# A change to a kernel

A Trainium2 kernel in raw Bass. Each change is traced through the code before it is run; then its result is given, and at the end why.

## The inputs

From the reference program:

~~~python
D_MODEL = 1024
BATCH = 1
SEQ = 512
DEPTH = 1
D_MIX = D_MODEL
ATTN_HEAD_DIM = 64
ATTN_HEADS = (D_MIX // 2) // ATTN_HEAD_DIM
ATTN_KV_HEADS = 2
ATTN_WIDTH = ATTN_HEADS * ATTN_HEAD_DIM
ATTN_KV_WIDTH = ATTN_KV_HEADS * ATTN_HEAD_DIM
WINDOW = 128
BLOCK = 128
ROPE_THETA = 10000.0
GLA_HEADS = 4
GLA_WIDTH = D_MIX - ATTN_WIDTH
GLA_DV = GLA_WIDTH // GLA_HEADS
GLA_DK = GLA_DV // 2
GLA_QK_WIDTH = GLA_HEADS * GLA_DK
GLA_GATE_RANK = 16
GLA_GATE_TAU = 16.0
GLA_CHUNK = 64
D_FF = 2816
PLE_DIM = 256
EPS = 1e-6
IN_SIZES = (ATTN_WIDTH, ATTN_KV_WIDTH, ATTN_KV_WIDTH,
            GLA_QK_WIDTH, GLA_QK_WIDTH, GLA_WIDTH, GLA_GATE_RANK, GLA_WIDTH)
D_IN = sum(IN_SIZES)
DEPTH_2 = 2
CHUNK = 64
Q_BLOCK = 128
ROPE_THETA_2 = 500000.0
ROPE_FRACTION = 4
NORM_EPS = 1e-6
N_MIXERS = 2
DIFF_HEAD_DIM = 64
DIFF_HEADS = D_MODEL // (2 * DIFF_HEAD_DIM)
DIFF_V_DIM = 2 * DIFF_HEAD_DIM
DSA_HEAD_DIM = 64
DSA_HEADS = D_MODEL // DSA_HEAD_DIM
DSA_Q_RANK = D_MODEL // 4
def setup_inputs(seed=0):
    out = dict(first_inputs(seed))
    for name, value in second_inputs(seed + 1).items():
        if name != "x":
            out[name + "_2"] = value
    return out
def setup_inputs(seed=0):
    import zlib
    import numpy as np
    out = dict(_drawn_inputs(seed))
    spreads = {}
    factors = {'q_norm': 7.131,
     'k_norm': 6.378,
     'attn_sinks': 7.237,
     'gla_b_gate': 2.745,
     'ple_gate_norm': 4.716,
     'norm_mix_2': 2.681,
     'norm_mlp_2': 2.733,
     'diff_q_norm_2': 5.074,
     'diff_k_norm_2': 5.011,
     'diff_lam_k1_2': 6.801,
     'diff_subln_2': 4.07,
     'dsa_cq_norm_2': 7.723,
     'dsa_q_norm_2': 8.0,
     'dsa_k_norm_2': 8.0}
    for name, (base, spread) in spreads.items():
        noise = np.random.default_rng([zlib.crc32(name.encode()), seed]).standard_normal(out[name].shape)
        drawn = base * np.exp(spread * noise) if base else spread * noise
        out[name] = __import__('jax').numpy.asarray(drawn.astype(out[name].dtype))
    for name, factor in factors.items():
        out[name] = (out[name] * factor).astype(out[name].dtype)
    return out
~~~

## The kernel

This version passes the check below. Parts that the changes do not touch are left out, as marked.

~~~python
from contextlib import ExitStack
import math
import numpy as np
import concourse.bass as bass
from concourse import mybir
F32 = mybir.dt.float32
F32R = mybir.dt.float32r
BF16 = mybir.dt.bfloat16
I32 = mybir.dt.int32
U8 = mybir.dt.uint8
ALU = mybir.AluOpType
ACT = mybir.ActivationFunctionType
# ... lines 13 to 18 left out
BC = 256
# ... lines 20 to 76 left out
def plan():
    at, n = {}, 0
    for name, groups, per in (("ffn1", GROUPS1, 2), ("mix", None, 10), ("wout1", None, 4), ("ffn2", GROUPS1, 2),
                              ("gate", None, 4), ("diff", None, 12), ("wout2", None, 4),
                              ("mlp0", GROUPS2, 1), ("dsa", None, 12), ("wout3", None, 4),
# ... lines 82 to 96 left out
def program(nc, io, out):
    at = plan()
    NB = at["end"]
    ctx = ExitStack()
    with ctx:
# ... lines 102 to 104 left out
        def sem(name):
            if name not in sems:
                sems[name] = ctx.enter_context(nc.semaphore(name))
            return sems[name]
        x_res = sb("x_res", [P, KT, S])
        w_raw = sb("w_raw", [P, 2, KT * BC])
        w_hi = sb("w_hi", [P, 2, KT * BC], F32R)
        w_lo = sb("w_lo", [P, 2, KT * BC], F32R)
# ... lines 113 to 179 left out
        def wait_lo(e, c, j=0):
            e.wait_ge(sem("lo_done"), 2 * j + (c + 1))
        def load(e, c, j, src, nk=KT, cols=BC):
            if c >= 2 or not isinstance(j, int):
                e.wait_ge(sem("lo_done"), 2 * j + (c - 1))
            dst = w_raw[:, c % 2, :].rearrange("p (k f) -> p k f", f=BC)[:, 0:nk, 0:cols]
            e.dma_start(dst, src).then_inc(sem(f"landed{c % 2}"), 16)
        def used(c):
            if c == at["dsa"] + 3:
                return 2 * 2 * BC
            return KT * BC
        def hi(e, c, j=0):
            if c >= NB:
                return
            e.wait_ge(sem(f"landed{c % 2}"), 16 * j + 16 * (c // 2 + 1))
# ... lines 195 to 197 left out
            e.activation(w_hi[:, c % 2, 0:n], w_raw[:, c % 2, 0:n], ACT.Copy).then_inc(sem("hi_done"), 1)
        def lo(e, c, j=0):
            if c >= NB:
                return
            e.wait_ge(sem("hi_done"), 2 * j + (c + 1))
            n = used(c)
            e.tensor_tensor(w_lo[:, c % 2, 0:n], w_raw[:, c % 2, 0:n], w_hi[:, c % 2, 0:n].bitcast(F32),
                            ALU.subtract).then_inc(sem("lo_done"), 1)
# ... lines 206 to 292 left out
        def _(sp):
# ... lines 294 to 380 left out
            def load_proj():
                c = at["proj"]
                sp.wait_ge(sem("lo_done"), c - 1)
                sp.dma_start(w_raw[:, c % 2, :].rearrange("p (k f) -> p k f", k=2),
                             rows(io["ple_w_proj"][0], 0, 2)).then_inc(sem(f"landed{c % 2}"), 16)
# ... lines 386 to 417 left out
            c, v = at["dsa"], rows(io["dsa_w_in_2"][0], 0, KT)
            k0, v0 = 256, 1280
            def load2(c, w, cols):
                sp.wait_ge(sem("lo_done"), c - 1)
                sp.dma_start(w_raw[:, c % 2, 0:2 * cols].rearrange("p (k f) -> p k f", k=2),
                             rows(w, 0, 2)).then_inc(sem(f"landed{c % 2}"), 16)
# ... lines 424 to 463 left out
        def _(pe):
# ... lines 465 to 474 left out
            def wtile(c, k, m, width=P):
                at0 = k * BC + m * P
                return w_hi[:, c % 2, at0:at0 + width], w_lo[:, c % 2, at0:at0 + width]
# ... lines 478 to 488 left out
            def tok_part(c, m, width, per_bank, after=None, a=(xg_hi, xg_lo), mid=None):
                for t in range(NT):
                    dst = two(c, m + t // per_bank)[:, (t % per_bank) * width:(t % per_bank + 1) * width]
                    ts = slice(t * P, (t + 1) * P)
# ... lines 493 to 613 left out
            def a1_scores(u):
# ... lines 615 to 624 left out
                for b in range(2):
                    n = 2 * (u % 2) + b
                    for half in range(2):
                        hs = slice(HD * half, HD * half + HD)
# ... lines 629 to 661 left out
            def gla_diagonal(hp):
                for I in range(NT):
                    for half in range(2):
                        hs, at0 = slice(HD * half, HD * half + HD), slice(I * P, (I + 1) * P)
# ... lines 666 to 677 left out
            def gla_level(l):
                pe.wait_ge(sem("gla_k"), FORMED.index(l) + 1)
                pe.wait_ge(sem("gla_q"), (2, 4, 5, 7, 8, 9, 10)[FORMED.index(l)])
                for hp in range(2):
                    for I in range(NT):
                        for half in range(2):
                            hs, q0 = slice(HD * half, HD * half + HD), (hp * NT + I) * HD
# ... lines 685 to 687 left out
            def gla_cross(dst, hp, J, dq, qmat, q0, slot):
                for half in range(2):
                    hs, at0 = slice(HD * half, HD * half + HD), (J + dq) * P - q0
# ... lines 691 to 765 left out
            def embed(g):
                if g == 0:
# ... lines 768 to 770 left out
                    for t in range(KT):
                        if t >= 4:
                            pe.wait_ge(sem("emb_copied"), t - 3)
                        for k in range(2):
                            wt = slice(k * D + t * P, k * D + (t + 1) * P)
                            last = mm3(emb_bank(t), (w_hi[:, c % 2, wt], w_lo[:, c % 2, wt]),
# ... lines 777 to 820 left out
            def pairs_attention(name, dsa):
                units = MASK_UNITS if dsa else PAIR_UNITS
                def scores(u):
# ... lines 824 to 827 left out
                    if dsa:
# ... lines 829 to 834 left out
                    for cc in range(2):
                        hs = slice(HD * cc, HD * cc + HD)
                        mm(bank[2 * (u % 2) + cc][:, 0:w], q2[hs, g, n * P:(n + 1) * P], k2[hs, g, 0:w], True, False)
                    for cc in range(2):
                        dst = bank[2 * (u % 2) + cc]
                        if dsa and n:
# ... lines 841 to 844 left out
                def transposes(u):
                    g, n = units[u]
                    pe.wait_ge(*use(name, "_prob", u + 1))
                    if dsa:
# ... lines 849 to 861 left out
                def values(u):
# ... lines 863 to 866 left out
                    for J in range(n + 1):
                        for cc in range(2 if dsa else 1):
                            if dsa:
# ... lines 870 to 895 left out
            c = at["dsa"]
            def dots(n, heads):
                for hh in heads:
# ... lines 899 to 905 left out
                    hs = slice(HD * (hh % 2), HD * (hh % 2) + HD)
                    mm(bank[6 + u % 2][:, 0:(n + 1) * P], qi[hs, hh // 2, n * P:(n + 1) * P],
                       ki[hs, 0:(n + 1) * P]).then_inc(sem("dots"), 1)
            def up(c, n_tiles, width, after=None):
                begin(c)
                pe.wait_ge(*use("cq", "_out", 2))
                for t in range(n_tiles):
                    if t >= 2:
                        pe.wait_ge(sem("up_copied"), (0 if n_tiles == 4 else 3) + t - 1)
                    for k in range(2):
                        wt = slice(k * width + t * P, k * width + (t + 1) * P)
                        last = mm3(pair_bank(c, t), (w_hi[:, c % 2, wt], w_lo[:, c % 2, wt]),
# ... lines 918 to 995 left out
        def _(act):
# ... lines 997 to 1215 left out
            def pairs_attention(name, dsa):
                units = MASK_UNITS if dsa else PAIR_UNITS
# ... lines 1218 to 1226 left out
                def ptc(u):
# ... lines 1228 to 1231 left out
                    if dsa:
# ... lines 1233 to 1236 left out
                def out_tile(g):
                    act.wait_ge(*use(name, "_pv", 4 * (g + 1)))
                    if dsa:
# ... lines 1240 to 1255 left out
                if not dsa:
# ... lines 1257 to 1263 left out
            c = at["dsa"]
# ... lines 1265 to 1331 left out
        def _(dve):
# ... lines 1333 to 1345 left out
            def fin(p, t):
                dve.wait_ge(sem("xg_hi_done"), 8 * p + t + 1)
                stt(xg(p)[1][:, t, :], x_res[:, t, :], ngain(p, t), xg(p)[0][:, t, :].bitcast(F32),
                    ALU.mult, ALU.subtract).then_inc(sem("xg_done"), 1)
# ... lines 1350 to 1365 left out
            def residual(c, i, scale, p_next):
# ... lines 1367 to 1374 left out
                lo(dve, c + 2 + i)
            hcount, scount = [0], [0]
            def ffn(name, groups, p, gated, scale, p_next, between=None, before_down=None):
                hid_hi, hid_lo = hidden(p)
                stats(p)
                for g, tiles in enumerate(groups):
                    c, h0, s0 = at[name, g, "up"], hcount[0], scount[0]
                    hcount[0] += tiles // 2
                    def gated_pair(j, first=False):
                        evac_scaled(c, buf_a, j)
                        lo(dve, c + 2, j)
# ... lines 1386 to 1390 left out
                        tt(hid_lo[:, bass.ds(2 * j, 2), :], buf_d[:], hid_hi[:, bass.ds(2 * j, 2), :].bitcast(F32),
                           ALU.subtract).then_inc(sem("h_done"), 1)
                        lo(dve, c + 3, j)
                    def square_pair(j, first=False):
                        if first:
                            lo(dve, c + 2, j)
                        for s_ in range(2):
# ... lines 1398 to 1402 left out
                            tt(hid_lo[:, ht, :], buf_d[:], hid_hi[:, ht, :].bitcast(F32),
                               ALU.subtract).then_inc(sem("h_done"), 1)
                            if s_ or not first:
                                lo(dve, c + 2 + s_, j)
# ... lines 1407 to 1422 left out
            def gn_rsqrt(name):
# ... lines 1424 to 1429 left out
                tt(rs_lo[:], rs_wide, rs_hi[:].bitcast(F32), ALU.subtract).then_inc(use(name, "_rs")[0], 1)
# ... lines 1431 to 1445 left out
            def gq_rope(part):
                tiles = GN["gq"]["tiles"]
                for i in part:
# ... lines 1449 to 1461 left out
            def gn_split(name, dhi, dlo, rsqrt=True):
# ... lines 1463 to 1466 left out
                for i, (z, o, idx, g) in enumerate(tiles):
# ... lines 1468 to 1472 left out
                    tt(dlo[:, o, :], scaled(name, i), dhi[:, o, :].bitcast(F32), ALU.subtract).then_inc(use(name, "_out")[0], 1)
# ... lines 1474 to 1477 left out
            def angles(k):
# ... lines 1479 to 1484 left out
                for _ in range(3):
                    part = few_bits(left)
                    link(stt(r, turns, -part, src, ALU.mult, ALU.add))
                    left, src = left - part, r
# ... lines 1489 to 1492 left out
            def setup(g):
                if g == 1:
                    dve.wait_ge(sem("lam_exp"), 1)
                    link(ts(no_sinks, bank[6][:, 8:16], -1024.0, None, ALU.mult))
                    link(tt(gcol[:, 4:5], sm[:, 75:76], sm[:, 74:75], ALU.subtract))
# ... lines 1498 to 1518 left out
            for t in range(KT):
# ... lines 1520 to 1523 left out
                if t == 3:
                    lo(dve, 0)
            fin(0, KT - 1)
            lo(dve, 1)
# ... lines 1528 to 1531 left out
            for i in range(2):
                evac_scaled(c + i, aq[:, 2 * i:2 * i + 2, :])
                lo(dve, c + 2 + i)
# ... lines 1535 to 1539 left out
            lo(dve, c + 4)
            dve.wait_ge(sem("pe_blk"), c + 4)
            tt(glr, two(c + 3, 0)[0:16, :], rstd[0:16, :], ALU.mult).then_inc(sem("evac"), 1)
            lo(dve, c + 5)
# ... lines 1544 to 1546 left out
            lo(dve, c + 6)
# ... lines 1548 to 1556 left out
            link(tt(buf_b[:], buf_b[:], buf_c[:], ALU.subtract))
# ... lines 1558 to 1564 left out
            lo(dve, c + 7)
# ... lines 1566 to 1568 left out
            def gla_args(l):
                b = blocks(cum, l)
                ref = b[:, :, 0, LEVELS[l] - 1:LEVELS[l]].to_broadcast([P, S // LEVELS[l], LEVELS[l]])
                tt(blocks(flat(kl[l]), l)[:, :, 0, :], ref, b[:, :, 0, :], ALU.subtract)
                tt(odd(ql[l], l), b[:, :, 1, :], ref, ALU.subtract).then_inc(sem("gla_d"), 1)
# ... lines 1574 to 1586 left out
            lo(dve, c + 8)
# ... lines 1588 to 1593 left out
            lo(dve, c + 9)
            tt(gkx.rearrange("p m (t s) -> p (m t) s", s=P), c4.rearrange("p m t s -> p (m t) s")[:, :, P - 1:P].to_broadcast([P, 2 * NT, P]),
               c4.rearrange("p m t s -> p (m t) s"), ALU.subtract).then_inc(sem("gla_d"), 1)
# ... lines 1597 to 1607 left out
            def a1_max(h):
# ... lines 1609 to 1616 left out
                tt(sm[:, so + 12:so + 16].rearrange("p (a b) -> p a b", b=2), low, sink, ALU.subtract).then_inc(sem("a1_m"), 1)
# ... lines 1618 to 1624 left out
            def a1_lo(t):
                dve.wait_ge(sem("a1_hi"), t + 1)
                tt(h_lo[:, t, :], bank[6 + t % 2], h_hi[:, t, :].bitcast(F32), ALU.subtract).then_inc(sem("a1_out"), 1)
            for i in range(2):
                evac_scaled(c + 8 + i, gog[:, 2 * i:2 * i + 2, :])
                lo(dve, c + 10 + i)
# ... lines 1631 to 1685 left out
            def p_split():
                dve.wait_ge(sem("p_hi"), 1)
                dve.tensor_tensor(p_lo[:], psum[:, 6:8, :], p_hi[:].bitcast(F32), ALU.subtract).then_inc(sem("p_lo"), 1)
            def embed(g):
                if g == 0:
                    lo(dve, at["proj"] + 2)
# ... lines 1692 to 1703 left out
            for i in range(4):
# ... lines 1705 to 1710 left out
                lo(dve, c + 2 + i)
# ... lines 1712 to 1716 left out
            for i in range(4):
                evac_scaled(c + i, q2[:, 2 * i:2 * i + 2, :])
                lo(dve, c + 2 + i)
            gn_rsqrt("dq")
            dve.wait_ge(sem("tables"), 2)
            for i in range(4):
                evac_scaled(c + 4 + i, k2[:, 2 * i:2 * i + 2, :])
                lo(dve, c + 6 + i)
# ... lines 1725 to 1729 left out
            for i in range(4):
                evac_tok(c + 8 + i, v2, i * BC)
                lo(dve, c + 10 + i)
# ... lines 1733 to 1736 left out
            def pairs_attention(name, dsa, between=None):
                units = MASK_UNITS if dsa else PAIR_UNITS
# ... lines 1739 to 1743 left out
                def norm(u):
# ... lines 1745 to 1748 left out
                    if dsa:
# ... lines 1750 to 1758 left out
                def out_tile(g):
                    dve.wait_ge(*use(name, "_hi", g + 1))
                    n, g0 = g // 2, 4 * (g % 2)
                    part = slice(n * P, (n + 1) * P)
                    tt(h2_lo[:, g0:g0 + 4, part], bank[6 + g % 2].rearrange("p (a q) -> p a q", q=P),
                       h2_hi[:, g0:g0 + 4, part].bitcast(F32), ALU.subtract).then_inc(use(name, "_oc")[0], 1)
                smax(0)
                smax(1)
                for u, (g, n) in enumerate(units):
                    norm(u)
                    if u + 2 < len(units):
                        smax(u + 2)
                    if dsa and u % NT == 1 and u > NT:
                        out_tile(u // NT - 1)
                    if between:
                        between(u)
                if dsa:
                    out_tile(KT - 1)
            pairs_attention("a2", False)
            gn_split("sub", h2_hi, h2_lo)
            for i in range(4):
                residual(at["wout2"], i, 1.0, 5)
            ffn("mlp0", GROUPS2, 5, False, 1.0, 6)
            c = at["dsa"]
            rs_clear()
            stats(6)
            def index_sum(n, between=None):
                w = (n + 1) * P
                sc = index_score[n][:, 0:w]
                for hh in range(8):
                    u = 8 * (n - 1) + hh
                    dve.wait_ge(sem("dot_relu"), u + 1)
                    if hh == 0:
                        ts(sc, buf_c[:, u % 2, 0:w], widx[:, n, 0:1], None, ALU.mult).then_inc(sem("dot_acc"), 1)
                    else:
                        dve.wait_ge(sem("dot_acc"), u)
                        stt(sc, buf_c[:, u % 2, 0:w], widx[:, n, hh:hh + 1], sc, ALU.mult, ALU.add).then_inc(sem("dot_acc"), 1)
                    if between:
                        between(hh)
                dve.wait_ge(sem("dot_acc"), 8 * n)
                link(tt(sc[:, n * P:], sc[:, n * P:], chunk_mask, ALU.add))
            def take(n, part):
                sc = index_score[n][:, 0:(n + 1) * P]
                for j in part:
                    turn = (n - 1) * (TOPK // 8) + j + 1
                    dve.max(top8, sc).then_inc(sem("top8"), 1)
                    dve.wait_ge(sem("top8"), turn)
                    dve.match_replace(sc, top8, sc, -3e38).then_inc(sem("taken"), 1)
                    dve.wait_ge(sem("taken"), turn)
            def mask(n):
                ts(kmask[:, n - 1, 0:(n + 1) * P], index_score[n][:, 0:(n + 1) * P], -2e38, -BIG, ALU.is_gt,
                   ALU.mult).then_inc(sem("kmask_done"), 1)
            evac_scaled(c, cq)
            lo(dve, c + 2)
            evac_scaled(c + 1, k2[:, 0:2, :])
            gn_rsqrt("cq")
            lo(dve, c + 3)
            gn_split("cq", cq_hi, cq_lo, rsqrt=False)
            evac_scaled(c + 2, kw.unsqueeze(1), ms=(0,))
            lo(dve, c + 4)
            gn_rsqrt("kx")
            lo(dve, c + 5)
            gn_scale("kx", 0)
            dve.wait_ge(sem("widx_t"), 1)
            dve.tensor_scalar(widx, bank[7].rearrange("p (n f) -> p n f", f=P)[:, :, HD:HD + 8],
                              (8 ** -0.5) * (HD ** -0.5), None, ALU.mult).then_inc(sem("widx_read"), 1)
            rope(PACK["qi"])
            rope(PACK["kx"])
            evac_scaled(c + 4, k2[:, 2:4, :])
            lo(dve, c + 6)
            index_sum(1)
            take(1, range(0, 4))
            evac_scaled(c + 5, k2[:, 4:6, :])
            lo(dve, c + 7)
            index_sum(2)
            take(1, range(4, 9))
            evac_scaled(c + 6, k2[:, 6:8, :])
            lo(dve, c + 8)
            take(1, range(9, 11))
            index_sum(3)
# ... lines 1839 to 1848 stand in the diff
            gn_rsqrt("sq")
            for i in range(2):
                rope(PACK["sk"] + i)
# ... lines 1852 to 1858 stand in the diff
                gn_scale("sq", i + 1)
                take(2, ((13, 14), (15,))[i // 2 - 1])
            mask(2)
            gn_scale("sq", 6)
# ... lines 1863 to 1878 stand in the diff
            for u in range(0, 2 * NT, 2):
                dve.wait_ge(sem("y_tr"), u + 1)
                if u:
                    dve.wait_ge(sem("y_copied"), u)
                n = u // 2
                dve.tensor_copy(arena[:, n * D:n * D + S], bank[4 + u % 4]).then_inc(sem("y_copied"), 1)
        @block.gpsimd
        def _(pool):
            def add_squares(ready, done, r0, d0, dst):
                for t in range(1, KT):
                    pool.wait_ge(sem(ready), r0 + t + 1)
                    if t == 1:
                        ins = pool.tensor_tensor(dst, sq[:, 0, :], sq[:, 1, :], ALU.add)
                    else:
                        pool.wait_ge(sem(done), d0 + t - 1)
                        ins = pool.tensor_tensor(dst, dst, sq[:, t % 2, :], ALU.add)
                    ins.then_inc(sem(done), 1)
            def fin(p):
                add_squares("sq_done", "ssq_done", 8 * p, 7 * p, ssq[:])
            def gq_cos():
                for i in range(5):
                    pool.wait_ge(*use("gq", "_nrm", i + 1))
                    if i >= 2:
                        pool.wait_ge(*use("gq", "_out", i - 1))
                    pool.tensor_tensor(buf_c[:, i % 2, :], buf_a[:, i % 2, :], cos_t[:], ALU.mult).then_inc(use("gq", "_cos")[0], 1)
            def pack_cos(r):
                pool.wait_ge(sem("rope_rot"), r + 1)
                pool.tensor_tensor(buf_a[:, r % 2, :], buf_a[:, r % 2, :], cos_t[:], ALU.mult).then_inc(sem("rope_cos"), 1)
            def gla_q(q, q_raw, e):
                pool.wait_ge(sem("gla_e"), e)
                pool.tensor_tensor(q, q, q_raw, ALU.mult).then_inc(sem("gla_q"), 1)
            def level_q(l, e):
                gla_q(odd(ql[l], l), blocks(flat(gq), l)[:, :, 1, :], e)
            fin(0)
            fin(1)
            pool.wait_ge(sem("tables"), 1)
            gq_cos()
            gla_q(qx1, gq, 1)
            level_q(0, 2)
            gla_q(qx2, gq[:, :, 256:512], 3)
            level_q(1, 4)
            level_q(2, 5)
            gla_q(qx3, gq[:, :, 384:512], 7)
            level_q(5, 8)
            pool.wait_ge(sem("pe_blk"), at["mix"] + 10)
            pool.memset(free_x[:, 10:15, :], 0.0).then_inc(sem("gla_clear"), 1)
            for l, e in ((3, 9), (4, 10), (6, 11)):
                level_q(l, e)
            fin(2)
            add_squares("emb_sq", "emb_ssq", 0, 0, emb_sum)
            fin(3)
            fin(4)
            pool.wait_ge(sem("tables"), 2)
            for r in range(4):
# ... lines 1933 to 1940 stand in the diff
          "ffn2_w_down", "ple_gate_norm", "ple_w_gate", "ple_w_proj", "ple_norm", "positions_2", "norm_mix_2",
          "norm_mlp_2", "mlp_w1_2", "mlp_w2_2", "diff_w_in_2", "diff_q_norm_2", "diff_k_norm_2", "diff_lam_q1_2",
          "diff_lam_k1_2", "diff_lam_q2_2", "diff_lam_k2_2", "diff_subln_2", "diff_w_out_2", "dsa_w_in_2",
          "dsa_cq_norm_2", "dsa_w_uq_2", "dsa_w_uq_idx_2", "dsa_q_norm_2", "dsa_k_norm_2", "dsa_w_out_2"]
def kernel(**inputs):
    import concourse.bacc as bacc
    from concourse.bass_utils import run_bass_kernel_spmd
    nc = bacc.Bacc("TRN2", target_bir_lowering=False, num_devices=1)
    arrays, io = {}, {}
    given = {name: np.ascontiguousarray(inputs[name]) for name in INPUTS}
    for name, a in {**given, **constants()}.items():
        arrays["in_" + name] = a
        io[name] = nc.dram_tensor("in_" + name, a.shape, mybir.dt.from_np(a.dtype), kind="ExternalInput").ap()
    out = nc.dram_tensor("out_0", (1, S, D), F32, kind="ExternalOutput").ap()
    program(nc, io, out)
    r = run_bass_kernel_spmd(nc, [arrays], core_ids=[0])
    return r.results[0]["out_0"]
~~~

## The check

Each version is built for the chip and then run in the instruction-level simulator with its race detector on. The run must end, and the outputs must be finite and agree with the reference within bounds. A version can fail by a data race, a semaphore race, a deadlock, NaN or inf, wrong values, a read of memory that it has not written, or a refusal by the build. The simulator fills memory that was never written with NaN and refuses most reads of bytes that still belong to an earlier tile.

## Change 1, to the kernel above

~~~diff
--- before.py
+++ after.py
@@ -1839,10 +1839,7 @@
             take(1, range(11, 16))
             mask(1)
             gn_rsqrt("sk")
-            lo(dve, c + 9)
             for i in range(4):
-                if i == 3:
-                    lo(dve, c + 10)
                 gn_scale("sk", 2 * i)
                 gn_scale("sk", 2 * i + 1)
                 take(2, (2 * i, 2 * i + 1))
@@ -1852,7 +1849,6 @@
                 take(2, (8 + 2 * i, 9 + 2 * i))
             gn_scale("sq", 0)
             gn_scale("sq", 1)
-            lo(dve, c + 11)
             take(2, (12,))
             for i in (2, 4):
                 gn_scale("sq", i)
@@ -1863,16 +1859,15 @@
             gn_scale("sq", 7)
             rope(PACK["sq"])
             take(3, (0,))
-            lo(dve, c + 12)
             rope(PACK["sq"] + 1)
             take(3, range(1, 7))
-            lo(dve, c + 13)
             def top(u):
                 if u <= 8:
                     take(3, (7 + u,))
                 if u == 8:
                     mask(3)
             pairs_attention("a3", True, between=top)
+            dve.wait_ge(sem(f"landed{(c + 15) % 2}"), 16 * ((c + 15) // 2 + 1))
             for i in range(4):
                 residual(at["wout3"], i, 1.0, 7)
             ffn("mlp1", GROUPS2, 7, False, 1.0, None)
@@ -1933,8 +1928,27 @@
                 pack_cos(r)
             fin(5)
             fin(6)
-            for r in range(4, 10):
-                pack_cos(r)
+            pack_cos(4)
+            pack_cos(5)
+            c = at["dsa"]
+            def lo_parts(b):
+                pool.wait_ge(sem("hi_done"), b + 1)
+                pool.wait_ge(sem("lo_done"), b)
+                pool.wait_ge(sem(f"landed{(b + 1) % 2}"), 16 * ((b + 1) // 2 + 1))
+                for q in range(4):
+                    part = slice(q * 512, (q + 1) * 512)
+                    last = pool.tensor_tensor(w_lo[:, b % 2, part], w_raw[:, b % 2, part], w_hi[:, b % 2, part].bitcast(F32),
+                                              ALU.subtract)
+                last.then_inc(sem("lo_done"), 1)
+            lo_parts(c + 9)
+            pack_cos(6)
+            lo_parts(c + 10)
+            pack_cos(7)
+            lo_parts(c + 11)
+            pack_cos(8)
+            pack_cos(9)
+            lo_parts(c + 12)
+            lo_parts(c + 13)
             fin(7)
 INPUTS = ["x", "p", "ffn1_norm", "ffn1_w_gate", "ffn1_w_up", "ffn1_w_down", "mix_norm", "w_in", "q_norm", "k_norm",
           "attn_sinks", "gla_w_gate_up", "gla_b_gate", "gla_out_norm", "w_out", "ffn2_norm", "ffn2_w_gate", "ffn2_w_up",
~~~

### Trace

1. The hunks, in order.
- Hunk 1 drops `lo(dve, c + 9)` and `lo(dve, c + 10)`, the second from the `i == 3` trip of the "sk" loop.
- Hunk 2 drops `lo(dve, c + 11)`.
- Hunk 3 drops `lo(dve, c + 12)` and `lo(dve, c + 13)`. It adds a DVE wait on `landed{(c + 15) % 2}` after `pairs_attention("a3", ...)`.
- Hunk 4 unrolls `pack_cos(4..9)` on Pool and inserts `lo_parts(c+9)` to `lo_parts(c+13)`. These touch `w_raw`, `w_hi`, `w_lo`, `hi_done`, `lo_done` and `landed0/1`. No tile is added.

2. Block numbers. `plan()` gives "dsa" 12 blocks and "wout3" 4. So c..c+11 are dsa, c+12..c+15 are wout3, and mlp1 starts at c+16. DVE still does `lo` up to c+8, the last one after `evac_scaled(c + 6, ...)`. Pool does c+9 to c+13. `residual(at["wout3"], i, ...)` does `lo(dve, c' + 2 + i)` with c' = c+12, so c+14 to c+17. Every block has exactly one `lo`; none is missing or doubled.

3. Extent of each split. `used(b)` is 2048 except at c+3, and none of c+9..c+13 is c+3. Four parts of 512 cover 0:2048. The last trip, q = 3, is 1536:2048, the end of a slot of `KT * BC` = 2048. Complete and in bounds.

4. Operand legality. `pool.tensor_tensor(w_lo F32R, w_raw F32, w_hi.bitcast(F32), ALU.subtract)` has SBUF operands only, each on 128 partitions from partition 0. GPSIMD cannot touch PSUM, and nothing here does. It is the same subtraction with the same dtypes as the DVE form. The Trainium skill does not say that GpSimd may not write a float32r output. The sizes and types match what PE reads.

5. Does one increment on `last` cover the three earlier parts? The Trainium skill's GPSIMD reference says an instruction completes when all eight cores have finished, writes landed, and that each core takes its share of N+1 only after its share of N. When part 3 is complete on every core, each core has been through parts 0, 1 and 2. The parts touch disjoint columns, and none reads another's output, so the warning about cores reading each other's partitions does not apply. Closed.

6. Order of increments of `lo_done` between engines, first hand-over. DVE's `lo(c+8)` brings it to c+9. `lo_parts(c+9)` waits `lo_done >= c+9`, so Pool's increment follows every DVE increment and makes c+10. Then c+10 waits for c+10, and so on; `lo_parts(c+13)` waits c+13 and makes c+14. The counts are exact.

7. Second hand-over. Could DVE's `lo(c+14)` run before Pool's `lo_parts(c+13)`? By itself `lo` waits only `hi_done >= c+15`. The load of c+14 needs only `lo_done >= c+13`, so that wait alone would allow the swap. The added wait is for the landing of block c+15 at `16 * ((c+15)//2 + 1)`. `load` for c+15 first waits `lo_done >= (c+15) - 1` = c+14, which is Pool's last increment. DVE adds nothing to `lo_done` in between, so c+14 cannot be reached without Pool. DVE is ordered behind Pool before the first residual.

8. Can a wait on `landed` be met by a wrong DMA? Blocks alternate by parity, and the load of b+3 waits `lo_done >= b+2`, beyond Pool's own `lo(b)`. While Pool waits for block b+1, only that block's 16 can fill the last step. This is the same count that `hi` uses. The wait is also reachable: the load of b+1 needs `lo_done >= b`, which the preceding line already has. For b = c+9 it is the load of c+10 behind `lo_done >= c+9`; for b = c+13, the load of c+14 behind c+13. There is no cycle through the load itself.

9. Data hazards on the slots. Pool reads `w_raw[b%2]` and `w_hi[b%2]` after `hi_done >= b+1`. The load of b+2 over the same `w_raw` slot waits `lo_done >= b+1`, which Pool posts. `hi(b+2)` waits for that landing, so `w_hi` is not replaced under Pool's read. For `w_lo[b%2]`, PE must have finished block b-2. `lo` itself has no such wait, and `hi` overwrites `w_hi` of the same block b-2, which PE reads together with `w_lo`, so ACT must be ordered after PE there. Lines 195 to 197, where a wait for it could stand, are left out. With that order `hi_done >= b+1` carries it to Pool.

10. Deadlock: Pool's new order is cos4, cos5, lo9, cos6, lo10, cos7, lo11, cos8, cos9, lo12, lo13. DVE's old order put lo9 after the "qi" and "kx" ropes. So cos5 cannot need lo9. lo11 formerly came after both "sk" ropes, so neither cos6 nor cos7 needs it, and putting it after cos7 is safe. It is posted without waiting for the "sq" scaling.

11. Does cos8 or cos9 need lo12? Formerly lo12 stood between the two "sq" ropes; now it stands after both. Block c+12 belongs to wout3, whose operand is the attention output, so PE cannot run it before the "sq" rope. `hi(c+13)` needs the load of c+13, which waits `lo_done >= c+12`, that is lo11, already done. `hi(c+14)` overwrites the slot of block c+12, which PE uses only after attention. No path back is found.

12. Does cos6 need lo10? Formerly lo10 came before `rope(PACK["sk"])`; now it comes after `pack_cos(6)`, which waits `rope_rot >= 7`. If the producer of the seventh `rope_rot` stands behind PE block c+10 or behind `hi(c+12)`, Pool waits for ever. The producer and its place are in lines left out. Data does not demand it: "sk" is scaled from `k2`, filled from blocks c+1 and c+4 to c+6. `hi(c+11)` needs the load of c+11, which waits `lo_done >= c+10`, lo9 only, and PE's block c+9, also lo9. The printed lines show no cycle, but this one stays unproved.

13. Orderings lost with the removed DVE waits. The five `lo` calls also made DVE wait `hi_done`, and made `lo_done` carry DVE progress to PE. The visible neighbours have their own semaphores: `mask` posts `kmask_done`, `take` uses `top8` and `taken`, `index_sum` uses `dot_relu` and `dot_acc`, and `widx_read` covers bank 7. DVE evacuates no block after c+6 in the dsa part, so PE blocks c+9 to c+11 do not visibly lean on DVE for their banks. The waits at those blocks' starts are left out.

14. Pool's tail. `fin(7)` waits `sq_done` above 56, which comes from the wout3 stage; `lo_parts(c+13)` precedes it and needs none of that. DVE's new wait needs lo13, which needs cos9, and `rope(PACK["sq"] + 1)` on DVE stands before the wait. No cycle.

15. Weighing. The riskiest new access is the DVE/Pool sharing of `lo_done`. It is closed by `lo_done >= b` in `lo_parts` and by the wait for block c+15, whose load sits behind `lo_done >= c+14`. The remaining doubt is lo10 behind `pack_cos(6)`, a possible hang that nothing printed supports. The forecast is a pass.

Verdict before the run: it passes the check (chance of passing: 70 in 100).

### Result

The version passed the check. It also gave the right result on a Trainium2 chip.

## Why change 1 passed

A near version failed with a semaphore race:

~~~text
SemaphoreRace: DVE (I-14474) increments semaphore 109:lo_done from 149 to 150 and is not ordered after SP (I-792)'s wait for it >= 149, which can be met by Pool (I-15060) (incremented it to 149) and also by this update: on hardware the wait may pass after either.
~~~

From that version to this one:

~~~diff
--- before.py
+++ after.py
@@ -1868,4 +1868,5 @@
                     mask(3)
             pairs_attention("a3", True, between=top)
+            dve.wait_ge(sem(f"landed{(c + 15) % 2}"), 16 * ((c + 15) // 2 + 1))
             for i in range(4):
                 residual(at["wout3"], i, 1.0, 7)
@@ -1934,4 +1935,5 @@
                 pool.wait_ge(sem("hi_done"), b + 1)
                 pool.wait_ge(sem("lo_done"), b)
+                pool.wait_ge(sem(f"landed{(b + 1) % 2}"), 16 * ((b + 1) // 2 + 1))
                 for q in range(4):
                     part = slice(q * 512, (q + 1) * 512)
~~~

The riskiest point is `lo_done`, now incremented by DVE, then Pool, then DVE again. In the near version Pool's `lo_parts(c+13)` brings it to c+14, and DVE's `lo(dve, c + 2 + i)` in the first `residual` brings it to c+15. The message's 149 and 150 therefore likely give c = 135.

The SP wait for 149 is then likely the one before the load of block c+15, `2 * j + (c - 1)`. `lo` for c+14 waits only on `hi_done`, whose load needs just `lo_done` >= c+13. Nothing printed put DVE behind either Pool's increment or SP's wait.

The added `dve.wait_ge(sem(f"landed{(c + 15) % 2}"), ...)` does both. That landing exists only after SP has passed its wait, and Pool's last increment met that wait.

The rule behind the message: an update that could also meet a pending wait must be ordered after it or after the increments that the wait counted. Pool's new wait for block b+1 does the same before it raises `lo_done` from b to b+1, since that block's load waits for b. At b = c+9, where DVE's work hands over to Pool, `pool.wait_ge(sem("lo_done"), b)` already orders Pool's increment after DVE's, so the same report was not to be expected there. A version without only that line was not run.

The trace in hindsight. The forecast was right. Step 7 decided it, with the right line: the landing of c+15 sits behind `lo_done` >= c+14. It argued that DVE follows Pool, which is enough by itself; the message names the missing order behind SP's wait, which the same landing also supplies. Step 8 checked that Pool's `landed` wait is exact and reachable but did not say whether it is needed. Steps 9 (lines 195 to 197), 10, 12 and 13 leaned on left-out lines or on guesses about rope order; the pass settles the doubt of a hang over lo10 behind `pack_cos(6)` in step 12, and the chip run gave the right result too.

To carry over. When increments of one counting semaphore move to another engine, check at each hand-over that the next increment is ordered after the earlier engine's increment or after any wait for the value before it that either increment could meet, as the message reports for SP's wait. A landed load that sits behind such a wait can give that order.
